# A change to a kernel

A Trainium2 kernel in Tile for eight cores. Each change is traced through the code before it is run; then its result is given, and at the end why.

## The inputs

From the reference program:

~~~python
D_MODEL = 2048
BATCH = 1
SEQ = 256
DEPTH = 2
N_MIXERS = 2
N_SSM_LAYERS = (DEPTH + 1) // 2
N_ATTN_LAYERS = DEPTH // 2
SSM_EXPAND = 2
D_INNER = SSM_EXPAND * D_MODEL
SSM_HEAD_DIM = 64
SSM_HEADS = D_INNER // SSM_HEAD_DIM
SSM_GROUPS = 8
SSM_STATE = 128
CONV_WIDTH = 4
CHUNK = 128
CONV_DIM = D_INNER + 2 * SSM_GROUPS * SSM_STATE
IN_PROJ_DIM = D_INNER + CONV_DIM + SSM_HEADS
ATTN_GROUPS = ((128, 1), (512, 4), (2048, 16))
N_ATTN_GROUPS = len(ATTN_GROUPS)
HEADS_PER_GROUP = 16
ATTN_HEAD_DIM = 64
ATTN_WIDTH = HEADS_PER_GROUP * ATTN_HEAD_DIM
QKV_DIM = 3 * N_ATTN_GROUPS * ATTN_WIDTH
D_FF = 4 * D_MODEL
EPS = 1e-5
kernel_name = "hybrid_ssd_dilated_alibi_trunk"
_drawn_inputs = setup_float32
def setup_float32(seed: int = 0) -> dict:
    key = jax.random.key(0)
    ks = jax.random.split(key, 20)
    f32 = jnp.float32
    nS, nA, L = N_SSM_LAYERS, N_ATTN_LAYERS, DEPTH
    def normal(k, shape, scale):
        return jax.random.normal(k, shape, f32) * scale
    x = jax.random.normal(ks[0], (BATCH, SEQ, D_MODEL), f32)
    norm_mix = 1.0 + normal(ks[1], (L, D_MODEL), 0.02)
    norm_mlp = 1.0 + normal(ks[2], (L, D_MODEL), 0.02)
    ssm_w_in = normal(ks[3], (nS, D_MODEL, IN_PROJ_DIM), D_MODEL ** -0.5)
    ssm_conv_w = normal(ks[4], (nS, CONV_WIDTH, CONV_DIM), CONV_WIDTH ** -0.5)
    ssm_conv_b = normal(ks[5], (nS, CONV_DIM), 0.02)
    dt0 = jnp.exp(jax.random.uniform(ks[6], (nS, SSM_HEADS), f32,
                                     math.log(1e-3), math.log(1e-1)))
    ssm_dt_bias = dt0 + jnp.log(-jnp.expm1(-dt0))
    ssm_a_log = jnp.log(jax.random.uniform(ks[7], (nS, SSM_HEADS), f32, 1.0, 16.0))
    ssm_d = 1.0 + normal(ks[8], (nS, SSM_HEADS), 0.02)
    ssm_norm_w = 1.0 + normal(ks[9], (nS, D_INNER), 0.02)
    ssm_w_out = normal(ks[10], (nS, D_INNER, D_MODEL), D_INNER ** -0.5)
    attn_w_qkv = normal(ks[11], (nA, D_MODEL, QKV_DIM), D_MODEL ** -0.5)
    attn_w_o = normal(ks[12], (nA, ATTN_WIDTH, D_MODEL), ATTN_WIDTH ** -0.5)
    mlp_w1 = normal(ks[13], (L, D_MODEL, D_FF), D_MODEL ** -0.5)
    mlp_w2 = normal(ks[14], (L, D_FF, D_MODEL), D_FF ** -0.5)
    final_norm = 1.0 + normal(ks[15], (D_MODEL,), 0.02)
    return {"x": x, "norm_mix": norm_mix, "norm_mlp": norm_mlp,
            "ssm_w_in": ssm_w_in, "ssm_conv_w": ssm_conv_w, "ssm_conv_b": ssm_conv_b,
            "ssm_dt_bias": ssm_dt_bias, "ssm_a_log": ssm_a_log, "ssm_d": ssm_d,
            "ssm_norm_w": ssm_norm_w, "ssm_w_out": ssm_w_out,
            "attn_w_qkv": attn_w_qkv, "attn_w_o": attn_w_o,
            "mlp_w1": mlp_w1, "mlp_w2": mlp_w2, "final_norm": final_norm}
def setup_float32(seed=0):
    import zlib
    import numpy as np
    out = dict(_drawn_inputs(seed))
    spreads = {}
    factors = {'norm_mlp': 2.763, 'ssm_d': 5.63, 'ssm_norm_w': 3.545, 'final_norm': 2.749}
    for name, (base, spread) in spreads.items():
        noise = np.random.default_rng([zlib.crc32(name.encode()), seed]).standard_normal(out[name].shape)
        drawn = base * np.exp(spread * noise) if base else spread * noise
        out[name] = __import__('jax').numpy.asarray(drawn.astype(out[name].dtype))
    for name, factor in factors.items():
        out[name] = (out[name] * factor).astype(out[name].dtype)
    return out
def setup_inputs():
    return {k: jnp.asarray(v).astype(jnp.bfloat16) for k, v in setup_float32(0).items()}
~~~

## The kernel

This version passes the check below. Parts that the changes do not touch are left out, as marked.

~~~python
import numpy as np
import ml_dtypes
from concourse import mybir, bass
from concourse.replica_groups import get_hbm_peer
BF = mybir.dt.bfloat16
F32 = mybir.dt.float32
I32 = mybir.dt.int32
ACT = mybir.ActivationFunctionType
ALU = mybir.AluOpType
AX = mybir.AxisListType
CORES = ("core_a", "core_b", "hbm")
EPS = 1e-5
NEG = -1e30
DEPTH = 3
def input_shard_spec():
    return {
        "ssm_w_out": (None, CORES, None),
        "attn_w_o": (None, CORES, None),
        "mlp_w1": (None, None, CORES),
        "mlp_w2": (None, CORES, None),
    }
def _consts():
    expand = np.zeros((8, 512))
    for c in range(512):
        expand[c // 64, c] = 1
    n = 48
    sl = np.exp2(-8.0 * np.arange(1, n + 1) / n).reshape(3, 16)
    slopes = np.stack([np.concatenate([sl[:, 2 * c], sl[:, 2 * c + 1]]) for c in range(8)])
    b = lambda a: np.ascontiguousarray(a.astype(ml_dtypes.bfloat16))
    return b(expand), np.ascontiguousarray(slopes.astype(np.float32))
def kernel(tc, ins, outs):
    nc = tc.nc
    PS = bass.MemoryType.PSUM
# ... lines 34 to 37 left out
    with ExitStack() as es:
        P = es.enter_context(tc.tile_pool(name="p", bufs=1))
        W = es.enter_context(tc.tile_pool(name="w", bufs=1))
        T = es.enter_context(tc.tile_pool(name="t", bufs=2))
        ACC = es.enter_context(tc.tile_pool(name="acc", bufs=6, space=PS))
        SM = es.enter_context(tc.tile_pool(name="sm", bufs=2, space=PS))
        es.enter_context(nc.allow_low_precision("bf16 kernel"))
        ET = mybir.EngineType
        es.enter_context(tc.manual_schedule(engines={ET.PE, ET.Activation, ET.DVE, ET.SP}))
        def acc(shape, dt=F32, nm="acc"):
            return ACC.tile(shape, dt, name=nm, tag="acc")
        def sm(shape, dt=F32, nm="sm"):
            return SM.tile(shape, dt, name=nm, tag="sm")
        xf = []
        for h in range(2):
            t = W.tile([128, 2048], BF, name=f"xf{h}", tag=f"w2_3_{h}")
            xf.append(t)
        aq = nc.scalar
        dist = P.tile([128, 256], I32, name="dist")
        nc.gpsimd.iota(dist[:], [[-1, 256]], base=128, channel_multiplier=1)
        rows = lambda ap: ap.rearrange("(m p) -> m p", p=128)
        vn = P.tile([128, 128], BF, name="vn")
        vec = P.tile([128, 128], BF, name="vec")
        vec0 = P.tile([128, 128], BF, name="vec0")
# ... lines 62 to 64 left out
        epst = P.tile([128, 1], F32, name="epst")
        nc.vector.memset(epst[:], EPS)
        cm = P.tile([128, 528], BF, name="cm")
# ... lines 68 to 71 left out
        ident, uincl, lstrict, meanm, sel = (cm[:, 0:128], cm[:, 128:256], cm[:, 256:384], cm[:, 384:512], cm[:, 512:528])
        d128 = dist[:, 0:128]
        nc.vector.memset(meanm, 1.0 / 2048)
        nc.vector.tensor_scalar(ident, d128, 128.0, None, op0=ALU.is_equal)
# ... lines 76 to 78 left out
        warm = P.tile([128, 1], F32, name="warm")
        nc.scalar.activation(warm[:], epst[:], ACT.Abs_reciprocal_sqrt)
        expd = P.tile([8, 512], BF, name="expd")
        hv = P.tile([128, 16], BF, name="hv")
# ... lines 83 to 92 left out
        dsk = P.tile([8, 1], BF, name="dsk")
        nc.gpsimd.dma_start(out=dsk[:], in_=ins["ssm_d"][0, bass.ds(pidg * 8, 8)].rearrange("(p o) -> p o", o=1))
        win = ins["ssm_w_in"]
        chain = []
        gate = []
        def wload(out, in_, depth=DEPTH):
            d = nc.sync.dma_start(out=out, in_=in_)
            while gate:
                tc.add_manual_dep(d.ins, gate.pop().ins.name,
                                  mybir.DependencyInfo(mybir.DependencyClass.Sync, mybir.DependencyReason.DATA), reason="after exchange")
            if len(chain) >= depth:
                tc.add_manual_dep(d.ins, chain[-depth].ins.name,
                                  mybir.DependencyInfo(mybir.DependencyClass.Sync, mybir.DependencyReason.DATA), reason="queue depth")
            chain.append(d)
        def wtile(tag, shape):
            return W.tile(shape, BF, name=tag, tag=tag)
        def kview(ap):
            return ap.rearrange("(k p) c -> p k c", p=128)
        nc.sync.dma_start(out=xf[1][:], in_=ins["x"][0, 128:256, :])
        wx = []
        for q in range(4):
            t = wtile(f"s{q}", [128, 4, 512])
            wload(out=t[:], in_=kview(win[0, q * 512:(q + 1) * 512, bass.ds(pid * 512 + 4096, 512)]))
            wx.append(t)
        wdt = wtile("wdt", [128, 16, 8])
        wload(out=wdt[:], in_=kview(win[0, :, bass.ds(pid * 8 + 10240, 8)]))
        wbc = []
        par = pid % 2
        for b in range(2):
            t = wtile(f"bc{b}", [128, 8, 256])
            wload(out=t[:], in_=kview(win[0, b * 1024:(b + 1) * 1024, bass.ds(pid * 128 + par * 896 + 8192, 256)]))
            wbc.append(t)
        xo = W.tile([32, 2048], BF, name="xo", tag="w2_2_1")
        nc.sync.dma_start(out=xo[:], in_=ins["x"][0].rearrange("(h t) f -> h t f", h=2)[:, bass.ds(pid * 16, 16), :])
        wz = []
        for q in range(4):
            t = wtile(f"s{4 + q}", [128, 4, 512])
            wload(out=t[:], in_=kview(win[0, q * 512:(q + 1) * 512, bass.ds(pid * 512, 512)]))
            wz.append(t)
        wout = []
        for n in range(4):
            t = wtile(f"wo{n}", [128, 4, 512])
            wload(out=t[:], in_=kview(ins["ssm_w_out"][0, :, n * 512:(n + 1) * 512]))
            wout.append(t)
        def wpart(t, src, n):
            m = t[:].shape[1] // n
            for i in range(n):
                wload(out=t[:, i * m:(i + 1) * m], in_=kview(src[i * m * 128:(i + 1) * m * 128]), depth=4)
                yield 1
        def load_mlp(l, w1, w2):
            for fh in range(2):
                for q in range(4):
                    t = w1[fh][q] = wtile(f"w1_{fh}_{q}", [128, 4, 512])
                    yield from wpart(t, ins["mlp_w1"][l, q * 512:(q + 1) * 512, fh * 512:(fh + 1) * 512], 2)
            for n in range(4):
                for q in range(2):
                    t = w2[n][q] = wtile(f"w2_{n}_{q}", [128, 4, 512])
                    yield from wpart(t, ins["mlp_w2"][l, q * 512:(q + 1) * 512, n * 512:(n + 1) * 512], 2)
        rsb = [P.tile([128, 2048], BF, name=f"rsb{h}") for h in range(2)]
        agb = [P.tile([128, 8, 256], BF, name=f"agb{h}") for h in range(2)]
        rbc = P.tile([128, 2, 2, 128], BF, name="rbc")
        snd = P.tile([128, 2, 2, 128], BF, name="snd")
# ... lines 155 to 157 left out
        def do_ag(h, src):
            s = sems.pop(0)
            inc = cc.remote_dma_broadcast_einops(agb[h][:], src[:], remote_sem=s, repeat="R p f -> S p R f")
            cc.wait_inc(s, inc, acquire=[agb[h][:]])
        def do_rsp(h, c0, c1, src):
            s = sems.pop(0)
            cs = slice(c0, c1)
            inc = cc.remote_dma_broadcast_einops(rsb[h][:, cs], src[:, cs], remote_sem=s, rearrange="R (S a) f -> S (R a) f")
            cc.wait_inc(s, inc, acquire=[rsb[h][:, cs]])
        def do_rs2(h, c, src):
            do_rsp(h, c * 1024, (c + 1) * 1024, src)
        def do_rs(h, src):
            s = sems.pop(0)
            inc = cc.remote_dma_broadcast_einops(rsb[h][:], src[:], remote_sem=s, rearrange="R (S a) f -> S (R a) f")
            cc.wait_inc(s, inc, acquire=[rsb[h][:]])
        def rsqrt(out, ms, scale):
            nc.scalar.activation(out, ms, ACT.Abs_reciprocal_sqrt, scale=scale, bias=epst[:])
        dgx = []
        def xin(h):
            jk = T.tile([128, 2048], BF, name="jk", tag="y4", bufs=2)
            ss = T.tile([128, 4], F32, name="ss")
            for c in range(2):
                ca, cb = c * 1024, c * 1024 + 512
                nc.scalar.activation(jk[:, ca:ca + 512], xf[h][:, ca:ca + 512], ACT.Square, accum_out=ss[:, 2 * c:2 * c + 1])
                nc.vector.scalar_tensor_tensor(jk[:, cb:cb + 512], xf[h][:, cb:cb + 512], 1.0, xf[h][:, cb:cb + 512],
                                               op0=ALU.mult, op1=ALU.mult, accum_out=ss[:, 2 * c + 1:2 * c + 2])
            st = T.tile([128, 1], F32, name="st")
            nc.vector.tensor_reduce(st[:], ss[:], axis=AX.X, op=ALU.add)
            r0 = T.tile([128, 1], F32, name="r0")
            rsqrt(r0[:], st[:], 1.0 / 2048)
            d = T.tile([128, 128], BF, name="dgx")
            nc.vector.tensor_scalar(d[:], ident, r0[:], 2048.0, op0=ALU.mult, op1=ALU.mult)
            dgx.append((d, r0))
        def preload(func):
            nc.scalar.activation(warm[:], epst[:], func)
        def xtrans(h):
            pts = []
            for i in range(4):
                pt = acc([128, 4, 128], nm="pt")
                for k in range(4):
                    c = i * 4 + k
                    nc.tensor.matmul(pt[:, k], lhsT=xf[h][:, c * 128:(c + 1) * 128], rhs=ident, start=True, stop=True)
                pts.append(pt)
                if h == 0 and i == 1:
                    pv = sm([128, 32], F32, "pv")
                    nc.tensor.matmul(pv[:], lhsT=vn[0:32, :], rhs=cm[0:32, 0:32], start=True, stop=True)
                    nc.vector.tensor_copy(vt[:, 0:32], pv[:])
            for i, pt in enumerate(pts):
                dst = agb[h][:].rearrange("p a b -> p (a b)")[:, i * 512:(i + 1) * 512].rearrange("p (k t) -> p k t", k=4)
                if i % 2 == 0:
                    nc.vector.tensor_tensor(dst, pt[:], vt[:, i * 4:i * 4 + 4].unsqueeze(2).broadcast_to([128, 4, 128]), op=ALU.mult)
                else:
                    for k in range(4):
                        nc.scalar.activation(dst[:, k], pt[:, k], ACT.Copy, scale=vt[:, i * 4 + k:i * 4 + k + 1])
        rb = P.tile([128, 2, 128], F32, name="rb")
        def xr(h):
            prb = sm([128, 128], F32, "prb")
            nc.tensor.matmul(prb[:], lhsT=meanm, rhs=dgx[h][0][:], start=True, stop=True)
            nc.vector.tensor_copy(rb[:, h], prb[:])
        def rbb(h, n):
            return rb[:, h].unsqueeze(1).broadcast_to([128, n, 128])
        def warmup(n):
            pw_ = sm([128, 128], F32, "pwarm")
            for _ in range(n):
                nc.tensor.matmul(pw_[:], lhsT=vec0[:], rhs=vec0[:], start=True, stop=True)
        vt = P.tile([128, 128], F32, name="vt")
        warmup(26)
# ... lines 225 to 228 left out
        xT = P.tile([128, 2, 16, 16], F32, name="xT")
        def xown():
            px = acc([128, 16, 32], nm="px")
            for m in range(16):
                nc.tensor.matmul(px[:, m, :], lhsT=xo[:, m * 128:(m + 1) * 128], rhs=cm[0:32, 0:32], start=True, stop=True)
            for h in range(2):
                nc.vector.tensor_copy(xT[:, h], px[:, :, h * 16:(h + 1) * 16])
        NS = [None, None]
        LAST = [None, None]
        def norm1q(h, dve=False):
            sq = T.tile([128, 16, 16], BF, name="sq", tag=f"sq{h}", bufs=1)
            if dve:
                nc.vector.tensor_tensor(sq[:], xT[:, h], xT[:, h], op=ALU.mult)
            else:
                nc.scalar.activation(sq[:], xT[:, h], ACT.Square)
            NS[h] = [sq, None]
        def norm1g(h, g0):
            gx = T.tile([128, 16, 16], F32, name="gx", tag=f"gx{h}", bufs=1)
            nc.vector.tensor_tensor(gx[:], xT[:, h], vt[:, g0:g0 + 16].unsqueeze(2).broadcast_to([128, 16, 16]), op=ALU.mult)
            NS[h][1] = gx
        def norm1s(h):
            sq, _ = NS[h]
            sqs = T.tile([128, 16], BF, name="sqs", tag=f"sqs{h}", bufs=1)
            nc.vector.tensor_reduce(sqs[:], sq[:].rearrange("p m t -> p t m"), axis=AX.X, op=ALU.add)
            NS[h][0] = sqs
        def norm2(h):
            sqs, gx = NS[h]
            pst = sm([128, 16], F32, "pst")
            sqs = sqs if isinstance(sqs, list) else [sqs[:]]
            for i, q in enumerate(sqs):
                nc.tensor.matmul(pst[:], lhsT=meanm, rhs=q, start=i == 0, stop=i == len(sqs) - 1)
            r = T.tile([128, 16], F32, name="r", tag=f"r{h}")
            rsqrt(r[:], pst[:], 1.0)
            hm = T.tile([128, 256], BF, name="hm", tag=f"hm{h}", bufs=1)
            LAST[0] = nc.vector.tensor_tensor(hm[:].rearrange("p (m t) -> p m t", m=16), gx[:], r[:].unsqueeze(1).broadcast_to([128, 16, 16]), op=ALU.mult)
            return hm
        def hk0(h, k):
            return agb[h][:].rearrange("p a b -> p (a b)")[:, k * 128:(k + 1) * 128]
        def hk(h, k):
            return agb[h][:, :, k * 16:(k + 1) * 16]
        ngA = P.tile([128, 8], F32, name="ngA")
        dch = P.tile([128, 4], F32, name="dch")
        dgD = P.tile([128, 4, 128], BF, name="dgD")
        dgW = wtile("dgb", [128, 24, 128])
        def prep():
            nc.vector.tensor_scalar(uincl, d128, 128.0, None, op0=ALU.is_le)
            nc.vector.tensor_scalar(lstrict, d128, 128.0, None, op0=ALU.is_gt)
            sel_i = P.tile([128, 16], I32, name="seli")
            nc.vector.tensor_single_scalar(sel_i[:], dist[:, 0:16], 15, op=ALU.bitwise_and)
            nc.vector.tensor_scalar(sel, sel_i[:], 0.0, None, op0=ALU.is_equal)
            pv2 = sm([128, 34], F32, "pv2")
            nc.tensor.matmul(pv2[:], lhsT=vec[:], rhs=cm[:, 0:34], start=True, stop=True)
            nc.vector.tensor_copy(vt[:, 80:114], pv2[:])
            pv3 = sm([128, 80], F32, "pv3")
            nc.tensor.matmul(pv3[:], lhsT=vn[:], rhs=cm[:, 0:80], start=True, stop=True)
            nc.vector.tensor_copy(vt[:, 32:80], pv3[:, 32:80])
            nc.scalar.activation(ngA[:], hv[:, 8:16], ACT.Exp)
            nc.vector.tensor_scalar(ngA[:], ngA[:], -1.0, None, op0=ALU.mult)
            for m in (4, 5, 0, 1, 2, 3):
                for t in range(4):
                    c = 80 + 4 * t + m if m < 4 else 96 + 2 * t + m - 4
                    (nc.vector if m > 3 else nc.gpsimd).tensor_scalar(dgW[:, t * 6 + m], ident, vt[:, c:c + 1], None, op0=ALU.mult)
        def prep2():
            pd = sm([128, 4], F32, "pd")
            for m in range(4):
                nc.tensor.matmul(pd[:, m:m + 1], lhsT=expd[:, m * 128:(m + 1) * 128], rhs=dsk[:], start=True, stop=True)
            nc.vector.tensor_copy(dch[:], pd[:])
            for m in range(4):
                nc.gpsimd.tensor_scalar(dgD[:, m], ident, dch[:, m:m + 1], None, op0=ALU.mult)
        uT = P.tile([128, 6, 260], BF, name="uT")
        nc.vector.memset(uT[:, :, 0:4], 0.0)
        state = P.tile([128, 512], BF, name="state")
        def b3(ap, n, m):
            return ap.unsqueeze(2).broadcast_to([128, n, m])
        R = [{}, {}]
        def dt2(h):
            r = R[h]
            pdt = sm([128, 8], F32, "pdt")
            for k in range(16):
                nc.tensor.matmul(pdt[:], lhsT=hk0(h, k), rhs=wdt[:, k, :], start=k == 0, stop=k == 15)
            d0 = T.tile([128, 8], F32, name="d0")
            nc.vector.scalar_tensor_tensor(d0[:], pdt[:], dgx[h][1][:], hv[:, 0:8], op0=ALU.mult, op1=ALU.add)
            dt = r["dt"] = T.tile([128, 8], F32, name="dt")
            nc.scalar.activation(dt[:], d0[:], ACT.Softplus)
            a = T.tile([128, 8], F32, name="a")
            nc.vector.tensor_tensor(a[:], dt[:], ngA[:], op=ALU.mult)
            ah = r["ah"] = T.tile([128, 8], BF, name="ah")
            nc.vector.tensor_copy(ah[:], a[:])
            al = r["al"] = T.tile([128, 8], BF, name="al")
            nc.vector.tensor_tensor(al[:], a[:], ah[:], op=ALU.subtract)
        def dt3(h):
            r = R[h]
            ah, al = r["ah"], r["al"]
            pc = sm([128, 16], F32, "pc")
            nc.tensor.matmul(pc[:, 0:8], lhsT=uincl, rhs=ah[:], start=True, stop=False, skip_group_check=True)
            nc.tensor.matmul(pc[:, 0:8], lhsT=uincl, rhs=al[:], start=False, stop=True, skip_group_check=True)
            nc.tensor.matmul(pc[:, 8:16], lhsT=lstrict, rhs=ah[:], start=False, stop=False, skip_group_check=True)
            nc.tensor.matmul(pc[:, 8:16], lhsT=lstrict, rhs=al[:], start=False, stop=True, skip_group_check=True)
            ec = r["ec"] = T.tile([128, 16], F32, name="ec")
            nc.scalar.activation(ec[:], pc[:], ACT.Exp)
            aU = r["aU"] = T.tile([128, 2, 8, 128], BF, name="aU", tag="y4", bufs=2)
            ub = uincl.unsqueeze(1).broadcast_to([128, 8, 128])
            nc.vector.tensor_tensor(aU[:, 0], ub, b3(ah[:], 8, 128), op=ALU.mult)
            nc.vector.tensor_tensor(aU[:, 1], ub, b3(al[:], 8, 128), op=ALU.mult)
        def dt4(h):
            r = R[h]
            LT = r["LT"] = T.tile([128, 8, 128], BF, name="LT", tag="b2", bufs=5)
            for g in range(2):
                pl = acc([128, 4, 128], nm="pl")
                for v in range(2):
                    nc.tensor.matmul(pl[:], lhsT=lstrict, rhs=r["aU"][:, v, g * 4:(g + 1) * 4, :], start=v == 0, stop=v == 1)
                nc.scalar.activation(LT[:, g * 4:(g + 1) * 4], pl[:], ACT.Exp)
        def s1x(h):
            o = 4 + h * 128
            pxx = acc([128, 4, 128], nm="pxx")
            for k in range(16):
                for m in range(4):
                    nc.tensor.matmul(pxx[:, m], lhsT=wx[k // 4][:, k % 4, m * 128:(m + 1) * 128], rhs=hk0(h, k),
                                     start=(k == 0 and m == 0), stop=k == 15, skip_group_check=True)
                    yield 1
            nc.vector.tensor_tensor(uT[:, 0:4, o:o + 128], pxx[:], rbb(h, 4), op=ALU.mult)
        def s1bc(h):
            o = 4 + h * 128
            pbc = acc([128, 2, 128], nm="pbc")
            for k in range(16):
                for b in range(2):
                    nc.tensor.matmul(pbc[:, b], lhsT=wbc[k // 8][:, k % 8, b * 128:(b + 1) * 128], rhs=hk0(h, k),
                                     start=(k == 0 and b == 0), stop=k == 15, skip_group_check=True)
                    yield 1
            nc.scalar.activation(snd[:, :, h, :], pbc[:], ACT.Copy)
# ... lines 359 to 372 left out
        def s1z(h):
            r = R[h]
            zs = r["zs"] = T.tile([128, 4, 128], BF, name="zs", tag="b1", bufs=6)
            n = 2 if h else 4
            for m0 in range(0, 4, n):
                pz = acc([128, n, 128], nm="pz")
                for k in range(16):
                    for m in range(n):
                        c = (m0 + m) * 128
                        nc.tensor.matmul(pz[:, m], lhsT=wz[k // 4][:, k % 4, c:c + 128], rhs=hk0(h, k),
                                         start=(k == 0 and m == 0), stop=k == 15, skip_group_check=True)
                        yield 1
                zr = T.tile([128, n, 128], F32, name="zr", tag="f3", bufs=2)
                nc.vector.tensor_tensor(zr[:], pz[:], rbb(h, n), op=ALU.mult)
                nc.scalar.activation(zs[:, m0:m0 + n], zr[:], ACT.Silu)
        def conv(h):
            o = 4 + h * 128
            xs = R[h]["xs"] = T.tile([128, 6, 128], BF, name="xs")
            for g, ms in enumerate(((4, 5), (0, 1, 2, 3))):
                pcv = acc([128, 4, 128], nm="pcv")
                for i, m in enumerate(ms):
                    for t in range(4):
                        nc.tensor.matmul(pcv[:, i], lhsT=dgW[:, t * 6 + m, :], rhs=uT[:, m, o - 3 + t:o + 125 + t],
                                         start=t == 0, stop=t == 3)
                for i, m in enumerate(ms):
                    nc.scalar.activation(xs[:, m], pcv[:, i], ACT.Silu, bias=vt[:, 104 + m:105 + m])
        def ssd1(h):
            r = R[h]
            xs, dt, LT = r["xs"], r["dt"], r["LT"]
            pcb = sm([128, 128], F32, "pcb")
            nc.tensor.matmul(pcb[:], lhsT=xs[:, 4], rhs=xs[:, 5], start=True, stop=True)
            cbm = T.tile([128, 128], BF, name="cbm")
            nc.vector.tensor_tensor(cbm[:], pcb[:], uincl, op=ALU.mult)
            M = r["M"] = T.tile([128, 8, 128], BF, name="M", tag="b2", bufs=5)
            nc.vector.tensor_tensor(M[:], LT[:], cbm[:].unsqueeze(1).broadcast_to([128, 8, 128]), op=ALU.mult)
            pxt = sm([128, 5, 128], BF, "pxt")
            for m in range(4):
                nc.tensor.transpose(pxt[:, m], xs[:, m], ident)
            if h == 0:
                nc.tensor.transpose(pxt[:, 4], xs[:, 4], ident)
                btk = r["btk"] = T.tile([128, 128], BF, name="btk", tag="b1", bufs=6)
                nc.scalar.copy(btk[:], pxt[:, 4])
            xdt = r["xdt"] = T.tile([128, 512], BF, name="xdt", tag="b1", bufs=6)
            nc.vector.tensor_tensor(xdt[:].rearrange("p (j d) -> p j d", j=8), pxt[:, 0:4].rearrange("p m (j d) -> p (m j) d", d=64),
                                    b3(dt[:], 8, 64), op=ALU.mult)
        def ssd2(h):
            r = R[h]
            xs, ec, M, xdt = r["xs"], r["ec"], r["M"], r["xdt"]
            py = acc([128, 512], nm="py")
            for m in range(4):
                nc.tensor.matmul(py[:, m * 128:(m + 1) * 128], lhsT=xs[:, m], rhs=dgD[:, m, :], start=m == 0, stop=False, skip_group_check=True)
            for j in range(8):
                nc.tensor.matmul(py[:, j * 64:(j + 1) * 64], lhsT=M[:, j, :], rhs=xdt[:, j * 64:(j + 1) * 64], start=False, stop=True, skip_group_check=True)
            ygb = r["ygb"] = T.tile([128, 512], BF, name="ygb", tag="b1", bufs=6)
            if h == 0:
                nc.vector.tensor_copy(ygb[:], py[:])
            else:
                po = acc([128, 512], nm="poff")
                nc.tensor.matmul(po[:], lhsT=xs[:, 5], rhs=state[:], start=True, stop=True)
                t1 = T.tile([128, 512], F32, name="t1", tag="f3", bufs=2)
                nc.vector.tensor_tensor(t1[:].rearrange("p (j d) -> p j d", j=8), po[:].rearrange("p (j d) -> p j d", j=8),
                                        b3(ec[:, 0:8], 8, 64), op=ALU.mult)
                nc.vector.tensor_tensor(ygb[:], t1[:], py[:], op=ALU.add)
        def ssd_state1(h):
            r = R[h]
            xdd = r["xdd"] = T.tile([128, 512], BF, name="xdd", tag="b1", bufs=6)
            nc.vector.tensor_tensor(xdd[:].rearrange("p (j d) -> p j d", j=8), r["xdt"][:].rearrange("p (j d) -> p j d", j=8),
                                    b3(r["ec"][:, 8:16], 8, 64), op=ALU.mult)
        def ssd_state2(h):
            r = R[h]
            pst = acc([128, 512], nm="pstt")
            nc.tensor.matmul(pst[:], lhsT=r["btk"][:], rhs=r["xdd"][:], start=True, stop=True)
            nc.scalar.copy(state[:], pst[:])
        def ssd3(h):
            for _ in ssd3_gen(h):
                pass
        def ssd3_gen(h):
            r = R[h]
            pyt = sm([128, 4, 128], BF, "pyt")
            for m in range(4):
                nc.tensor.transpose(pyt[:, m], r["ygb"][:, m * 128:(m + 1) * 128], ident)
            yT = r["yT"] = T.tile([128, 4, 128], BF, name="yT", tag="b1", bufs=6)
            yg = T.tile([128, 4, 128], F32, name="yg", tag="f3", bufs=2)
            ysq = r["ysq"] = T.tile([128, 4, 128], BF, name="ysq", tag="b1", bufs=6)
            def sqpart(ms):
                nc.vector.tensor_tensor(yg[:, ms], pyt[:, ms], r["zs"][:, ms], op=ALU.mult)
                nc.scalar.activation(ysq[:, ms], yg[:, ms], ACT.Square)
            for m0 in (0, 2):
                for m in (m0, m0 + 1):
                    nc.vector.scalar_tensor_tensor(yT[:, m], pyt[:, m], vt[:, 110 + m:111 + m], r["zs"][:, m], op0=ALU.mult, op1=ALU.mult)
                if h and m0 == 0:
                    sqpart(slice(0, 2))
                yield
            sqpart(slice(2 * h, 4))
        def ystat(h):
            r = R[h]
            pss = sm([128, 1], F32, "pss")
            for m in range(4):
                nc.tensor.matmul(pss[:], lhsT=r["ysq"][:, m], rhs=meanm[:, 0:1], start=m == 0, stop=m == 3)
            ry = r["ry"] = T.tile([128, 1], F32, name="ry")
            rsqrt(ry[:], pss[:], 4.0)
            if h == 0:
                preload(ACT.Silu)
        def lastblock(lhs, rhs, nk, dst, scale=None, cuts=(0, 256, 512)):
            for c in range(len(cuts) - 1):
                cs = slice(cuts[c], cuts[c + 1])
                n = cuts[c + 1] - cuts[c]
                pw = acc([128, n], nm="pw")
                for k in range(nk):
                    nc.tensor.matmul(pw[:], lhsT=lhs(k), rhs=rhs(k, cs), start=k == 0, stop=k == nk - 1)
                    yield n // 128
                evac(c, dst[:, cs], pw[:], scale() if scale else None)
        def evac(n, dst, src, scale=None):
            if n % 2:
                if scale is None:
                    i = nc.vector.tensor_copy(dst, src)
                else:
                    i = nc.vector.tensor_scalar(dst, src, scale, None, op0=ALU.mult)
            else:
                if scale is None:
                    i = nc.scalar.copy(dst, src)
                else:
                    i = nc.scalar.activation(dst, src, ACT.Copy, scale=scale)
            LAST[n % 2] = i
        def outp(h):
            r = R[h]
            ys = T.tile([128, 2048], BF, name="ys", tag="y4", bufs=2)
            pws = []
            nk = 2 if h else 4
            for k0 in range(0, 4, nk):
                for n in range(3):
# ... lines 504 to 512 left out
                    if n == 1 + h:
                        for i in range(2):
                            evac(i, ys[:, i * 512:(i + 1) * 512], pws[i][:], r["ry"][:])
                        do_rs2(h, 0, ys)
                    if n == 2:
                        evac(n, ys[:, n * 512:(n + 1) * 512], pws[n][:], r["ry"][:])
            yield from lastblock(lambda k: r["yT"][:, k], lambda k, cs: wout[3][:, k, cs], 4, ys[:, 1536:2048], lambda: r["ry"][:])
            do_rs2(h, 1, ys)
        def fold(h):
            pf = acc([128, 16, 16], nm="pf")
            for m in range(16):
                nc.tensor.matmul(pf[:, m], lhsT=rsb[h][:, m * 128:(m + 1) * 128], rhs=sel, start=True, stop=True)
            nc.vector.tensor_tensor(xT[:, h], xT[:, h], pf[:], op=ALU.add)
        def step1(h, g0):
            fold(h)
            norm1q(h)
            norm1g(h, g0)
            norm1s(h)
        def step1f(h, c):
            ms = slice(c * 8, (c + 1) * 8)
            pf = acc([128, 8, 16], nm="pf")
            for i in range(8):
                m = c * 8 + i
                nc.tensor.matmul(pf[:, i], lhsT=rsb[h][:, m * 128:(m + 1) * 128], rhs=sel, start=True, stop=True)
            if c == 0:
                sq = T.tile([128, 16, 16], BF, name="sq", tag=f"sq{h}", bufs=1)
                NS[h] = [[sq[:, m] for m in range(16)], sq]
            sq = NS[h][1]
            nc.vector.tensor_tensor(xT[:, h, ms], xT[:, h, ms], pf[:], op=ALU.add)
            nc.scalar.activation(sq[:, ms], xT[:, h, ms], ACT.Square)
        def step2(h):
            do_ag(h, norm2(h))
        def mlp1(h, w1):
            aT = R[h]["aT"] = T.tile([128, 8, 128], BF, name="aT", tag="b2", bufs=5)
            for fh in range(2):
                pa = acc([128, 4, 128], nm="pa")
                for k in range(16):
                    for f in range(4):
                        nc.tensor.matmul(pa[:, f], lhsT=w1[fh][k // 4][:, k % 4, f * 128:(f + 1) * 128], rhs=hk(h, k),
                                         start=(k == 0 and f == 0), stop=k == 15, skip_group_check=True)
                        yield 1
                rl = T.tile([128, 4, 128], F32, name="rl", tag="f3", bufs=2)
                nc.scalar.activation(rl[:], pa[:], ACT.Relu)
                nc.vector.tensor_tensor(aT[:, fh * 4:(fh + 1) * 4], rl[:], rl[:], op=ALU.mult)
        def mlp2(h, w2, last=False):
            aT = R[h]["aT"]
            ys = T.tile([128, 2048], BF, name="ys", tag="y4", bufs=2)
# ... lines 560 to 564 left out
            for n in range(2):
                evac(n, ys[:, n * 512:(n + 1) * 512], pws[n][:])
            if last:
                do_rsp(h, 0, 1024, ys)
            pw = acc([128, 512], nm="pw")
            for f in range(8):
                nc.tensor.matmul(pw[:], lhsT=aT[:, f], rhs=w2[2][f // 4][:, f % 4, :], start=f == 0, stop=f == 7)
                yield 4
            evac(2, ys[:, 1024:1536], pw[:])
            lhs, rhs = lambda f: aT[:, f], lambda f, cs: w2[3][f // 4][:, f % 4, cs]
            if last:
# ... lines 576 to 584 left out
        kT = P.tile([128, 3, 256], BF, name="kT")
        vk = P.tile([128, 2, 3, 128], BF, name="vk")
        qp = [[P.tile([128, 3, 128], BF, name=f"qp{h}{e}") for e in range(2)] for h in range(2)]
        for h in range(2):
            nc.gpsimd.memset(qp[h][0][64:128], 0.0)
            nc.gpsimd.memset(qp[h][1][0:64], 0.0)
        w1a, w2a, w1b, w2b = ([[None] * 4 for _ in range(n)] for n in (2, 4, 2, 4))
        def prep_bias():
            ca = LD["ca"] = T.tile([128, 4, 256], BF, name="ca", tag="b2", bufs=5)
            tb = T.tile([128, 2, 256], I32, name="tb", tag="f3", bufs=2)
# ... lines 595 to 597 left out
            nc.vector.tensor_scalar(ca[:, 1], dist[:], 128.0, NEG, op0=ALU.is_gt, op1=ALU.mult)
            nc.vector.tensor_tensor(ca[:, 1], ca[:, 1], tf, op=ALU.add)
            for g, dil in ((1, 4), (2, 16)):
                nc.vector.tensor_single_scalar(tb[:, 0], dist[:], dil - 1, op=ALU.bitwise_and)
                nc.vector.tensor_scalar(ca[:, 1 + g], tb[:, 0], 0.0, NEG, op0=ALU.not_equal, op1=ALU.mult)
                nc.vector.tensor_tensor(ca[:, 1 + g], ca[:, 1 + g], tf, op=ALU.add)
            for e in range(2):
                for g in range(3):
                    nc.vector.scalar_tensor_tensor(LD["bias"][:, e, g], LD["ca"][:, 0], slp[:, e * 3 + g:e * 3 + g + 1], LD["ca"][:, 1 + g], op0=ALU.mult, op1=ALU.add)
        AS = [{}, {}]
        def qkv_qk(h):
# ... lines 609 to 623 left out
        def qkv_v(h):
            pv_ = acc([128, 3, 128], nm="pvv")
            for g in range(3):
                for k in range(16):
                    nc.tensor.matmul(pv_[:, g], lhsT=wq[6 + g][:, k, :], rhs=hk(h, k), start=k == 0, stop=k == 15)
                    yield 1
            vT = AS[h]["vT"] = T.tile([128, 3, 128], BF, name="vT", tag="b2", bufs=5)
            nc.vector.tensor_copy(vT[:], pv_[:])
        def vtrans(h):
            pvt = sm([128, 3, 128], BF, "pvt")
            for g in range(3):
                nc.tensor.transpose(pvt[:, g], AS[h]["vT"][:, g], ident)
            nc.scalar.copy(vk[:, h], pvt[:])
        def score(h, e):
            for _ in score_gen(h, e):
                pass
        def score_gen(h, e):
            nk = 128 * (h + 1)
            sb = T.tile([128, 3, nk], F32, name="sb", tag="f3", bufs=2)
            mx = T.tile([128, 3], F32, name="mx")
            pscs = []
            ptile = [acc([128, 2, nk], nm="psc"), acc([128, 1, nk], nm="psc")]
            for g in range(3):
                psc = ptile[g // 2][:, g % 2]
                nc.tensor.matmul(psc, lhsT=qp[h][e][:, g], rhs=kT[:, g, 0:nk], start=True, stop=True)
                pscs.append(psc)
            for g in range(3):
                nc.vector.tensor_tensor_reduce(sb[:, g], pscs[g], LD["bias"][:, e, g, 256 - nk:256], scale=1.0, scalar=3.0 * NEG,
                                               op0=ALU.add, op1=ALU.max, accum_out=mx[:, g:g + 1])
                yield
            nm = T.tile([128, 1], F32, name="nm")
            nc.vector.tensor_reduce(nm[:], mx[:], axis=AX.X, op=ALU.max, negate=True)
            yield
            pe = T.tile([128, 3, nk], BF, name="pe", tag="b2", bufs=5)
            den = T.tile([128, 1], F32, name="den")
            nc.scalar.activation(pe[:], sb[:], ACT.Exp, bias=nm[:], accum_out=den[:])
            AS[h][e] = pe, den
        def ptrans(h, e):
            pe, rd = AS[h][e]
            nb = 3 * (h + 1)
            ppt = acc([128, nb, 128], BF, nm="ppt")
            pef = pe[:].rearrange("p g k -> p (g k)")
            for b in range(nb):
                nc.tensor.transpose(ppt[:, b], pef[:, b * 128:(b + 1) * 128], ident)
            pT = T.tile([128, nb, 128], BF, name="pT", tag="b2", bufs=5)
            evac(e, pT[:], ppt[:])
            AS[h][e] = pT, rd
        def pval(h):
            nb = 3 * (h + 1)
            osb = AS[h]["o"] = T.tile([128, 128], BF, name="osb")
            for e in range(2):
                pT, den = AS[h][e]
                rd = T.tile([128, 1], F32, name="rd")
                nc.vector.reciprocal(rd[:], den[:])
                pov = sm([128, 64], F32, "pov")
                for b in range(nb):
                    g, kb = divmod(b, h + 1)
                    nc.tensor.matmul(pov[:], lhsT=pT[:, b], rhs=vk[:, kb, g, e * 64:(e + 1) * 64],
                                     start=b == 0, stop=b == nb - 1)
                nc.vector.tensor_scalar(osb[:, e * 64:(e + 1) * 64], pov[:], rd[:], None, op0=ALU.mult)
        def otrans(h):
            pot = sm([128, 128], BF, "pot")
            nc.tensor.transpose(pot[:], AS[h]["o"][:], ident)
            oT = AS[h]["oT"] = T.tile([128, 128], BF, name="oT")
            nc.vector.tensor_copy(oT[:], pot[:])
        def wop(h):
            ys = T.tile([128, 2048], BF, name="ys", tag="y4", bufs=2)
            for n in range(3):
                pw = acc([128, 512], nm="pw")
                nc.tensor.matmul(pw[:], lhsT=AS[h]["oT"][:], rhs=LD["wo"][:, n, :], start=True, stop=True)
                evac(n, ys[:, n * 512:(n + 1) * 512], pw[:])
                if n == 1 and h == 0:
                    do_rs2(h, 0, ys)
            for _ in lastblock(lambda k: AS[h]["oT"][:], lambda k, cs: LD["wo"][:, 3, cs], 1, ys[:, 1536:2048]):
                pass
            if h == 0:
                do_rs2(h, 1, ys)
            else:
                do_rs(h, ys)
        FN = [{}, {}]
        Z = {}
        def fin_prep():
            Z["t"] = wtile("dgb", [128, 24 * 128])
            Z["v"] = Z["t"][:, 0:8 * 257].rearrange("p (g c) -> p g c", c=257)[:, :, 0:256].rearrange("p g (i t e) -> p g i t e", i=2, e=8)[:, :, :, :, 0]
            nc.gpsimd.memset(Z["t"][:, 0:2048], 0.0)
            Z["sel"] = T.tile([128, 16], F32, name="fsel", bufs=1)
            nc.vector.tensor_reduce(Z["sel"][:], ident.rearrange("p (t g) -> p t g", g=8), axis=AX.X, op=ALU.add)
        def fin_fold(h, m0, m1):
            f = FN[h]
            if m0 == 0:
                f["sq"] = T.tile([128, 16, 16], BF, name="sq", tag=f"sq{h}", bufs=1)
                f["pst"] = sm([128, 16], F32, "pst")
                f["pft"] = [acc([128, 128], nm="pft") for _ in range(2)]
            n = m1 - m0
            pf = acc([128, n, 16], nm="pf")
            for i in range(n):
                m = m0 + i
                nc.tensor.matmul(pf[:, i], lhsT=rsb[h][:, m * 128:(m + 1) * 128], rhs=sel, start=True, stop=True)
            xs = xT[:, h, m0:m1]
            nc.vector.tensor_tensor(xs, xs, pf[:], op=ALU.add)
            nc.scalar.activation(f["sq"][:, m0:m1], xs, ACT.Square)
            g2 = lambda ap: ap.rearrange("p (g i) t -> p g i t", i=2)
            nc.vector.tensor_tensor(Z["v"][:, m0 // 2:m1 // 2], g2(xs),
                                    g2(vt[:, 64 + m0:64 + m1].unsqueeze(2).broadcast_to([128, n, 16])), op=ALU.mult)
        def fin_stat(h, m0, m1):
            f = FN[h]
            for m in range(m0, m1):
                nc.tensor.matmul(f["pst"][:], lhsT=meanm, rhs=f["sq"][:, m], start=m == 0, stop=m == 15)
            if m1 == 16:
                v = T.tile([128, 16], F32, name="fv")
                rsqrt(v[:], f["pst"][:], 1.0)
                fs = T.tile([128, 17], F32, name="fs")
                nc.vector.scalar_tensor_tensor(fs[:, 0:16], v[:], 1.0, Z["sel"][:], op0=ALU.mult, op1=ALU.mult, accum_out=fs[:, 16:17])
                f["r"] = fs[:, 16:17]
        def fin_trans(h, m0, m1):
            f = FN[h]
            for m in range(m0, m1):
                nc.tensor.matmul(f["pft"][m % 2][:], lhsT=Z["t"][:, m * 128:(m + 1) * 128], rhs=ident, start=m < 2, stop=m >= 14)
        def fin_out(h):
            f = FN[h]
            ft = T.tile([128, 256], BF, name="ft", tag=f"hm{h}", bufs=1)
            for i in range(2):
                evac(i, ft[:, i * 128:(i + 1) * 128], f["pft"][i][:], f["r"])
            ov = outs[0][0, h * 128:(h + 1) * 128].rearrange("(R t) (g c) -> R (t g) c", t=16, c=256).rearrange("R p c -> p R c")
            n = 2 + 2 * h
            for j in range(n):
                ps = slice(j * (128 // n), (j + 1) * (128 // n))
                s = sems.pop(0)
                inc = cc.remote_dma_broadcast_einops(agb[h][ps], ft[ps], remote_sem=s, repeat="R p f -> S p R f")
                cc.wait_inc(s, inc, acquire=[agb[h][ps]])
                (nc.scalar if h and j % 2 else nc.sync).dma_start(out=ov[ps], in_=agb[h][ps])
        wq = []
        slp = P.tile([128, 6], F32, name="slp")
        LD = {}
        def load_attn():
            nc.sync.dma_start(out=slp[:], in_=d_slope[bass.ds(pid, 1), :].broadcast_to([128, 6]))
            LD["bias"] = W.tile([128, 2, 3, 256], F32, name="bias", tag="dgb")
            qd = ins["attn_w_qkv"]
            QT = [f"s{i}" for i in range(8)] + ["wq8"]
            for b in range(9):
                t = wtile(QT[b], [128, 16, 128])
                wq.append(t)
                yield from wpart(t, qd[0, :, bass.ds(pid * 128 + b * 1024, 128)], 4)
            LD["wo"] = wtile("wo0", [128, 4, 512])
            for i in range(2):
                wload(out=LD["wo"][:, 2 * i:2 * i + 2], in_=ins["attn_w_o"][0].rearrange("p (n c) -> p n c", n=4)[:, 2 * i:2 * i + 2], depth=4)
                yield 1
        def gl(g, n=None):
            gate.extend([i for i in LAST if i is not None])
            run(g, n)
        def run(g, n=None):
            c = 0
            for u in g:
                c += u or 0
                if n is not None and c >= n:
                    return
        def chain_gens(*gs):
            for g in gs:
                yield from g
        xa, bca, za = s1x(0), s1bc(0), s1z(0)
        xb, bcb, zb = s1x(1), s1bc(1), s1z(1)
        for _ in range(2):
            run(xa, 16)
            run(xb, 16)
        xr(0)
        run(xa, 16)
        run(xb, 16)
        prep()
# ... lines 792 to 835 left out
        fold(0)
        norm1q(0, True)
        preload(ACT.Abs_reciprocal_sqrt)
        norm1s(0)
# ... lines 840 to 876 left out
        run(lb, 8)
        run(va, 8)
        score(0, 0)
        score(0, 1)
        run(va)
        ptrans(0, 0)
        run(qb, 4)
        ptrans(0, 1)
        run(qb, 4)
        vtrans(0)
        run(qb, 11)
        pval(0)
        run(qb, 13)
        otrans(0)
        run(qb, 5)
        wop(0)
        gl(lb, 5)
        run(qb, 43)
        preload(ACT.Abs_reciprocal_sqrt)
        step1f(0, 0)
        run(qb, 8)
        step1f(0, 1)
        norm1g(0, 48)
        run(qb)
        run(vb, 7)
        step2(0)
        preload(ACT.Exp)
        gl(lb, 16)
        run(vb, 9)
        score(1, 0)
        run(vb, 12)
        score(1, 1)
        run(vb)
        ma, mb = chain_gens(mlp1(0, w1b), mlp2(0, w2b, True)), chain_gens(mlp1(1, w1b), mlp2(1, w2b, True))
        run(ma, 20)
        vtrans(1)
        ptrans(1, 0)
        run(ma, 12)
        ptrans(1, 1)
        run(ma, 12)
        pval(1)
        run(ma, 13)
        otrans(1)
        run(ma, 8)
        wop(1)
        fin_prep()
        gl(lb)
        run(ma, 63)
        step1(1, 48)
        run(ma, 46)
        step2(1)
        run(ma)
        run(mb, 50)
        fin_fold(0, 0, 16)
        run(mb, 20)
        fin_trans(0, 0, 16)
        fin_stat(0, 0, 16)
        fin_out(0)
        run(mb)
        fin_fold(1, 0, 8)
        fin_stat(1, 0, 8)
        fin_trans(1, 0, 8)
        fin_fold(1, 8, 14)
        fin_fold(1, 14, 16)
        fin_stat(1, 8, 14)
        fin_stat(1, 14, 16)
        fin_trans(1, 8, 16)
        fin_out(1)
~~~

## The check

Each version is built for the chip and then run in the instruction-level simulator with its race detector on. The run must end, and the outputs must be finite and agree with the reference within bounds. A version can fail by a data race, a semaphore race, a deadlock, NaN or inf, wrong values, a read of memory that it has not written, or a refusal by the build. The simulator fills memory that was never written with NaN and refuses most reads of bytes that still belong to an earlier tile. Tile gives a tile its slot at its first write; tiles of one tag take their slots in the order in which the code first writes them, while other ready work may be reordered; a deadlock over slots is found when the kernel is built. The race detector takes semaphore waits and drains, with what follows from them, as order. Queue order serves between TensorE's matmuls and transposes, except in the row-tile case below; on another engine it does not order a compute instruction's write after an earlier compute instruction's read, whatever the distance. It also counts as data races, when nothing orders them, two engines on one PSUM bank and 32-partition quadrant, reads included; two matmuls from different row tiles of one tiling mode into one bank and quadrant; and two Pool instructions in which different Q7 cores both read or both write the same 16 partitions, the cores being counted from each operand's start partition. A wait on an engine's compute instruction covers its earlier compute instructions. Most reads of SBUF or PSUM bytes last written under another tensor's name are refused, padding included.

## Change 1, to the kernel above

~~~diff
--- before.py
+++ after.py
@@ -702,17 +702,12 @@
                 do_rs(h, ys)
         FN = [{}, {}]
         Z = {}
-        def fin_prep():
-            Z["t"] = wtile("dgb", [128, 24 * 128])
-            Z["v"] = Z["t"][:, 0:8 * 257].rearrange("p (g c) -> p g c", c=257)[:, :, 0:256].rearrange("p g (i t e) -> p g i t e", i=2, e=8)[:, :, :, :, 0]
-            nc.gpsimd.memset(Z["t"][:, 0:2048], 0.0)
-            Z["sel"] = T.tile([128, 16], F32, name="fsel", bufs=1)
-            nc.vector.tensor_reduce(Z["sel"][:], ident.rearrange("p (t g) -> p t g", g=8), axis=AX.X, op=ALU.add)
+        ZT = [P.tile([128, 2, 16, 8], BF, name=f"zt{h}") for h in range(2)]
         def fin_fold(h, m0, m1):
             f = FN[h]
             if m0 == 0:
-                f["sq"] = T.tile([128, 16, 16], BF, name="sq", tag=f"sq{h}", bufs=1)
-                f["pst"] = sm([128, 16], F32, "pst")
+                f["sq"] = T.tile([128, 16, 128], BF, name="fsq", bufs=1)
+                f["pst"] = sm([128, 1], F32, "pst")
                 f["pft"] = [acc([128, 128], nm="pft") for _ in range(2)]
             n = m1 - m0
             pf = acc([128, n, 16], nm="pf")
@@ -721,29 +716,26 @@
                 nc.tensor.matmul(pf[:, i], lhsT=rsb[h][:, m * 128:(m + 1) * 128], rhs=sel, start=True, stop=True)
             xs = xT[:, h, m0:m1]
             nc.vector.tensor_tensor(xs, xs, pf[:], op=ALU.add)
-            nc.scalar.activation(f["sq"][:, m0:m1], xs, ACT.Square)
+            nc.scalar.activation(f["sq"][:, m0:m1].rearrange("p m (t g) -> p m t g", g=8), xs.unsqueeze(3).broadcast_to([128, n, 16, 8]), ACT.Square)
             g2 = lambda ap: ap.rearrange("p (g i) t -> p g i t", i=2)
-            nc.vector.tensor_tensor(Z["v"][:, m0 // 2:m1 // 2], g2(xs),
+            nc.vector.tensor_tensor(ZT[h][:].rearrange("p i t g -> p g i t")[:, m0 // 2:m1 // 2], g2(xs),
                                     g2(vt[:, 64 + m0:64 + m1].unsqueeze(2).broadcast_to([128, n, 16])), op=ALU.mult)
         def fin_stat(h, m0, m1):
             f = FN[h]
             for m in range(m0, m1):
-                nc.tensor.matmul(f["pst"][:], lhsT=meanm, rhs=f["sq"][:, m], start=m == 0, stop=m == 15)
+                nc.tensor.matmul(f["pst"][:], lhsT=f["sq"][:, m], rhs=meanm[:, 0:1], start=m == 0, stop=m == 15)
             if m1 == 16:
-                v = T.tile([128, 16], F32, name="fv")
-                rsqrt(v[:], f["pst"][:], 1.0)
-                fs = T.tile([128, 17], F32, name="fs")
-                nc.vector.scalar_tensor_tensor(fs[:, 0:16], v[:], 1.0, Z["sel"][:], op0=ALU.mult, op1=ALU.mult, accum_out=fs[:, 16:17])
-                f["r"] = fs[:, 16:17]
-        def fin_trans(h, m0, m1):
+                f["r"] = T.tile([128, 1], F32, name="fs")
+                rsqrt(f["r"][:], f["pst"][:], 1.0)
+        def fin_trans(h):
             f = FN[h]
-            for m in range(m0, m1):
-                nc.tensor.matmul(f["pft"][m % 2][:], lhsT=Z["t"][:, m * 128:(m + 1) * 128], rhs=ident, start=m < 2, stop=m >= 14)
+            for i in range(2):
+                nc.tensor.matmul(f["pft"][i][:], lhsT=ZT[h][:, i].rearrange("p t g -> p (t g)"), rhs=ident, start=True, stop=True)
         def fin_out(h):
             f = FN[h]
             ft = T.tile([128, 256], BF, name="ft", tag=f"hm{h}", bufs=1)
             for i in range(2):
-                evac(i, ft[:, i * 128:(i + 1) * 128], f["pft"][i][:], f["r"])
+                evac(i, ft[:, i * 128:(i + 1) * 128], f["pft"][i][:], f["r"][:])
             ov = outs[0][0, h * 128:(h + 1) * 128].rearrange("(R t) (g c) -> R (t g) c", t=16, c=256).rearrange("R p c -> p R c")
             n = 2 + 2 * h
             for j in range(n):
@@ -919,7 +911,6 @@
         otrans(1)
         run(ma, 8)
         wop(1)
-        fin_prep()
         gl(lb)
         run(ma, 63)
         step1(1, 48)
@@ -929,16 +920,15 @@
         run(mb, 50)
         fin_fold(0, 0, 16)
         run(mb, 20)
-        fin_trans(0, 0, 16)
+        fin_trans(0)
         fin_stat(0, 0, 16)
         fin_out(0)
         run(mb)
         fin_fold(1, 0, 8)
         fin_stat(1, 0, 8)
-        fin_trans(1, 0, 8)
         fin_fold(1, 8, 14)
+        fin_stat(1, 8, 14)
         fin_fold(1, 14, 16)
-        fin_stat(1, 8, 14)
+        fin_trans(1)
         fin_stat(1, 14, 16)
-        fin_trans(1, 8, 16)
         fin_out(1)
~~~

### Trace

1. The diff, in order.
   - `fin_prep` goes: the `dgb` tile `Z["t"]`, its Pool memset, the view `Z["v"]`, `fsel` and its reduce.
   - `ZT` is new: two tiles `zt0`, `zt1` of [128, 2, 16, 8] BF in pool P.
   - `f["sq"]` moves from tag `sq{h}`, [128, 16, 16] BF, to a new tag `fsq`, [128, 16, 128] BF, bufs=1. `f["pst"]` becomes [128, 1].
   - The Square writes eight copies per token through a broadcast; the weighted product goes to `ZT[h]`.
   - `fin_stat` swaps its operands; `fv` goes and `fs` is [128, 1].
   - `fin_trans(h)` makes two single matmuls; `fin_out` takes `f["r"][:]`.
   - The call to `fin_prep` goes, and the tail calls are reordered.

2. Is the transpose the same function? Old view: group g starts at 257g, so element (g, i, t) sits at 257g + 128i + 8t = 128(2g+i) + 8t + g, that is block m = 2g+i, column 8t+g. The sum over blocks of one parity gave row 8t+g the value of block m.
   New: `ZT[h][:, i].rearrange("p t g -> p (t g)")` has column 8t+g directly. For m=0: g=0, i=0. For m=9: g=4, i=1. For m=15: g=7, i=1. The two forms agree, and one matmul with `start=True, stop=True` per `pft[i]` suffices.

3. Is every byte of `ZT[h]` written before the matmul? For h=0, one fold covers g 0..7. For h=1 the slices are `m0 // 2:m1 // 2` = 0:4, 4:7, 7:8, and `fin_trans(1)` follows all three. No zero fill is needed any more, since no column is left out. The removed memset served only `Z["t"]`, so its wait served nothing else. Closed.

4. Is the statistic right? `lhsT=f["sq"][:, m]` is [128 features, 128 columns (t g)], and `rhs=meanm[:, 0:1]` is [128, 1] of 1/2048. The output is [128, 1]: row 8t+g holds the sum of squares of token t over 2048. Sixteen values of m accumulate, start at m=0 and stop at m=15. The rows match those of `pft`, so `f["r"]` scales by partition correctly. Old `sel` by g and the reduce gave the same number.
   For h=1 the ranges 0:8, 8:14, 14:16 are in order; `fin_trans(1)` lies between the last two but writes other tiles. Two live PSUM tiles take separate banks, so its `start=True` does not clear the bits of `pst`; the Trainium skill's PSUM page limits the clearing to the written bank and quadrants.

5. Are the operands legal? The Square's input is F32 with a step of 0 in the last dim, its output is BF in SBUF, and the shapes are both [128, n, 16, 8]. The DVE product writes [128, n/2, 2, 16] with steps 1, 128 and 8 from SBUF inputs. The partition dim stays dim 0. `evac` gets a [128, 1] F32 scale. These close.

6. Can one buffer of `fsq` deadlock or race? The first write for h=1 is in `fin_fold(1, 0, 8)`, after `fin_stat(0, 0, 16)` in code order. The release depends on those PE reads, and they depend on nothing from `fin_fold(1, 0, 8)` or after it. No cycle. `sq0` and `sq1` keep their earlier users. With `fin_prep` gone, `dgb` ends its life with `bias`, so one wait for that slot disappears and none is added.

7. Is there room? Growth is 4096 + 2·512 = 5120 bytes per partition, less `fsel` and `fv` and part of `fs`. The tags look densely shared, so the sum is formed in bytes, each tile rounded up to 32.
   W: s0..s7, w1 (8), w2 (8), bc (2), wo (4), wq8 make 31 tags of 4096 = 126976; `dgb` 6144; `wdt` 256. Total 133376. `xf` and `xo` share w2 tags.
   P: dist 1024, vn/vec/vec0 768, epst 32, cm 1056, warm 32, expd 1024, hv 32, dsk 32 = 4000. rsb 8192 and agb 8192 give 20384. rbc, snd and rb give 23456. vt 512, xT 2048 → 26016. ngA 32, dch 32, dgD 1024, seli 64 → 27168. uT 3136, state 1024 → 31328. kT 1536, vk 1536, qp 3072, slp 32 → 37504.
   T: y4 8192; ss and st 128; r0 and r1 256; dgx 512; sq 1024; gx 2048; sqs 64; hm 1024; d0, dt, a, ah, al 320; ec 128 → 13696. b2 10240, b1 6144, f3 2·3072 = 6144 → 36224. xs 3072, cbm 512, ry 64, osb 512, oT 512 → 40896. mx, nm, den, rd 256 → 41152. Old tail: fsel 64, fv 128, fs 192 → 41536.

8. The old total from printed lines is 133376 + 37504 + 41536 = 212416. The Trainium skill's SBUF page gives trn2 224 KiB active less 16 KiB of DMA-descriptor scratch, 208 KiB = 212992. The old kernel fits with 576 bytes left, consistent with its passing; unseen lines can only use some of that.
   New: T loses 64 + 128 + 128 = 320 and gains 4096; P gains 1024. Total 212416 + 4800 = 217216, which is 4224 over.

9. Could a slip in the sum rescue it? Without rounding, the old sum falls by well under 1.5 KiB, still leaving the new one above the limit. All three pools live in one `ExitStack` to the end, so no tag's bytes return: `fsq` cannot borrow the idle `sq`, `dgb` or `s` tags, since it has its own tag. The left-out lines cannot lower the total.

10. Weighing. The arithmetic, the ordering and the PSUM use of the new tail all close. What remains is space: one new 4096-byte tag plus two 512-byte tiles against about half a KiB free. Allocation precedes any run, so a refusal for space would come first. The uncertainty lies in the allocator's exact limit. The forecast is a refusal by the build.

Verdict before the run: the build refuses it (chance of passing: 17 in 100).

### Result

The version was refused by the build.

~~~text
ValueError: Not enough space for pool "t" with 44.25 kb per partition, max_allocated=0 in MemoryType.SB. There was 39.96875 kb per partition left
Pool allocated at kernel.py:49
~~~

## Trying a fix

Steps 7 and 8 found it. Pool "t" needs 44.25 kb, the traced 41536 - 320 + 4096 = 45312 bytes, against 39.96875 kb = 40928 left: 4384 short. Moving `fsq` alone leaves 288, so `ZT`'s 1024 bytes must also go; `dgb` holds both.

~~~diff
--- before.py
+++ after.py
@@ -703,9 +703,8 @@
         FN = [{}, {}]
         Z = {}
-        ZT = [P.tile([128, 2, 16, 8], BF, name=f"zt{h}") for h in range(2)]
         def fin_fold(h, m0, m1):
             f = FN[h]
             if m0 == 0:
-                f["sq"] = T.tile([128, 16, 128], BF, name="fsq", bufs=1)
+                f["sq"] = wtile("dgb", [128, 18, 128])
                 f["pst"] = sm([128, 1], F32, "pst")
                 f["pft"] = [acc([128, 128], nm="pft") for _ in range(2)]
@@ -719,5 +718,5 @@
             nc.scalar.activation(f["sq"][:, m0:m1].rearrange("p m (t g) -> p m t g", g=8), xs.unsqueeze(3).broadcast_to([128, n, 16, 8]), ACT.Square)
             g2 = lambda ap: ap.rearrange("p (g i) t -> p g i t", i=2)
-            nc.vector.tensor_tensor(ZT[h][:].rearrange("p i t g -> p g i t")[:, m0 // 2:m1 // 2], g2(xs),
+            nc.vector.tensor_tensor(f["sq"][:, 16:18].rearrange("p i (t g) -> p g i t", g=8)[:, m0 // 2:m1 // 2], g2(xs),
                                     g2(vt[:, 64 + m0:64 + m1].unsqueeze(2).broadcast_to([128, n, 16])), op=ALU.mult)
         def fin_stat(h, m0, m1):
@@ -731,5 +730,5 @@
             f = FN[h]
             for i in range(2):
-                nc.tensor.matmul(f["pft"][i][:], lhsT=ZT[h][:, i].rearrange("p t g -> p (t g)"), rhs=ident, start=True, stop=True)
+                nc.tensor.matmul(f["pft"][i][:], lhsT=f["sq"][:, 16 + i], rhs=ident, start=True, stop=True)
         def fin_out(h):
             f = FN[h]
~~~

Pool "t" falls to 41216 bytes and 40928 + 1024 = 41952 are left, so 736 stay free. The new tile takes 4608 of the 6144 bytes of `dgb`. Its first write waits for the readers of `bias`, and half 1 waits for the matmuls of half 0, which come earlier in code order, so no cycle appears. All 18 blocks are written before they are read. A fault hidden behind the refusal remains the main risk. Chance of passing: 86 in 100.

The patched version passed the check.

The run confirms that both moves together fit and that the new tail's values pass; the patched version was not run on a chip. The patch cures the fault by taking less space. It gives up the separate `ZT` tile per half: half 1's product now waits for half 0's matmuls too. "must also go" is too strong: 288 bytes were missing, so saving one of the two 512-byte tiles would do.

## Why change 1 failed

The deciding rule is the build's capacity check. Pools `p`, `w` and `t` stay open in one `ExitStack`, so their sizes add up, and each tag holds `bufs` times its largest tile for as long as its pool is open, idle or not. `t` is placed last and gets what the other two leave.

Before the change, the last `Z["t"]` shared `dgb` with `dgW` and `bias`, and the squares used the existing `sq{h}` tags. The tail's wide data thus needed no bytes of its own.

On a chip. The build refuses this version, so no program exists and nothing reaches a chip.

The trace in hindsight. Steps 7 to 9 decided it, and by the right cause.

Step 8 is false in "fits with 576 bytes left" and "4224 over". By the message, the kernel before the change had 41952 − 41536 = 416 bytes left, and the overrun is 4384. The message does not print the limit; by its 40928 and the traced sums of `p` and `w`, the limit is 160 bytes below the 212992 that step 8 takes.

The doubt over the allocator's exact limit in step 10 did not change the outcome. Steps 2 to 6 were not run in the refused version. The patched version keeps the arithmetic, the operand order and the matmuls of the new tail, and it passed, which bears out steps 2, 4 and 5. For steps 3 and 6 it does so with both kinds of data in one `dgb` tile rather than in `ZT` and `fsq`.

To carry over. When a change adds a tag or widens the largest tile of a tag, add up all open pools in bytes, with `bufs` and padding counted. A tile that goes offsets the growth only if its tag goes with it or if the largest tile left in that tag is smaller.
